# A change to a kernel

A Trainium2 kernel in raw Bass. Each change is traced through the code before it is run; then its result is given, and at the end why.

## The inputs

From the reference program:

~~~python
D_MODEL = 1024
BATCH = 1
SEQ = 512
DEPTH = 2
HEAD_DIM = 64
GRID_W = 64
BLOCK = 128
NA_HEADS = 8
NA_ROW_K = 8
NA_COL_K = 16
SW_Q_HEADS = 8
SW_KV_HEADS = 2
SW_WINDOW = 128
DIFF_HEADS = 4
N_BRANCH = 3
BRANCH_W = 512
D_FF = 2816
ROPE_THETA = 10000.0
EPS = 1e-6
NEG = -1e30
A_W = NA_HEADS * HEAD_DIM
B_QW = SW_Q_HEADS * HEAD_DIM
B_KVW = SW_KV_HEADS * HEAD_DIM
C_QKW = 2 * DIFF_HEADS * HEAD_DIM
C_VW = DIFF_HEADS * 2 * HEAD_DIM
SPLIT_SIZES = (A_W, A_W, A_W, B_QW, B_KVW, B_KVW, C_QKW, C_QKW, C_VW, N_BRANCH * D_MODEL)
IN_COLS = sum(SPLIT_SIZES)
DEPTH_2 = 1
N_META = 16
NEG_INF = -1e30
SWA_WINDOW = 128
SWA_Q_HEADS = 8
SWA_KV_HEADS = 2
SWA_GROUP = SWA_Q_HEADS // SWA_KV_HEADS
FOX_HEADS = 8
LRU_WIDTH = D_MODEL // 2
LRU_BLOCKS = 8
LRU_BLOCK_DIM = LRU_WIDTH // LRU_BLOCKS
CONV_WIDTH = 4
LRU_C = 8.0
REL_BUCKETS = 32
REL_MAX_DIST = 128
D_FF_2 = ((-(-8 * D_MODEL // 3)) + 255) // 256 * 256
IN_COLS_2 = sum(SPLIT_SIZES_2)
_drawn_inputs = setup_inputs
def setup_inputs(seed=0):
    out = dict(first_inputs(seed))
    for name, value in second_inputs(seed + 1).items():
        if name != "x":
            out[name + "_2"] = value
    return out
def setup_inputs(seed=0):
    import zlib
    import numpy as np
    out = dict(_drawn_inputs(seed))
    spreads = {}
    factors = {'sw_sink': 8.0,
     'rel_bias_table_2': 3.363,
     'norm_mix_2': 4.657,
     'swa_sinks_2': 200.0,
     'conv_b_2': 3.486,
     'lru_b_r_2': 32.579,
     'lru_b_i_2': 8.0,
     'norm_ffn_2': 7.299}
    for name, (base, spread) in spreads.items():
        noise = np.random.default_rng([zlib.crc32(name.encode()), seed]).standard_normal(out[name].shape)
        drawn = base * np.exp(spread * noise) if base else spread * noise
        out[name] = __import__('jax').numpy.asarray(drawn.astype(out[name].dtype))
    for name, factor in factors.items():
        out[name] = (out[name] * factor).astype(out[name].dtype)
    return out
~~~

## The kernel

This version passes the check below. Parts that the changes do not touch are left out, as marked.

~~~python
import math
from contextlib import ExitStack
import numpy as np
import concourse.bass as bass
from concourse import mybir
F32 = mybir.dt.float32
F32R = mybir.dt.float32r
ALU = mybir.AluOpType
ACT = mybir.ActivationFunctionType
AX = mybir.AxisListType
MUL, ADD, SUB, MAX, MIN = ALU.mult, ALU.add, ALU.subtract, ALU.max, ALU.min
P = 128
# ... lines 13 to 34 left out
def consts():
# ... lines 36 to 46 left out
    c["mask_b"] = np.where(np.abs(q + P - k) <= 128, 0.0, NEG).astype(f)
    k1 = np.arange(P)[None, :]
    c["mask_t"] = np.where(k1 <= q, 0.0, NEG).astype(f)
# ... lines 50 to 57 left out
def pack(x):
# ... lines 59 to 64 left out
    out["dn"] = np.stack([tiles_t(a) for a in (x["ffn1_w_down"][0], x["ffn2_w_down"][0], x["ffn1_w_down"][1],
                                               x["ffn2_w_down"][1], x["w_ffn_out_2"][0])])
# ... lines 67 to 111 left out
    for t, (q0, k0) in enumerate(((0, 0), (16, 8), (48, 32))):
# ... lines 113 to 116 left out
        np.copyto(out["rpb"][..., 256 * t:256 * t + 256], x["na_rpb"][:, :, dr, np.clip(dc, 0, 30)],
                  where=(kc >= start) & (kc < start + 16))
# ... lines 119 to 126 left out
    bucket = np.where(d < 16, d, np.minimum(16 + (scaled * 16).astype(np.int32), 31))
    dist = d[:, None] + P - np.arange(2 * P)[None, :]
    out["sbias"] = np.full((8, P, 2 * P), NEG, f)
    for i in range(8):
        rows = x["rel_bias_table_2"][bucket[np.clip(dist, 0, P - 1)], i // 2 + 4 * (i % 2)]
        np.copyto(out["sbias"][i], rows, where=(dist >= 0) & (dist < P))
# ... lines 133 to 139 left out
    def up(self, *events):
        self.n += 1
        for event in events:
            self.at[event] = self.n
        return self.handle, 1
# ... lines 145 to 151 left out
    def wait_ge(self, signal, *event):
        if self.counted is None:
            return
        value = self.counted[signal][event]
        if self.passed.get(signal, 0) < value:
            self.passed[signal] = value
            self.e.wait_ge(signal.handle, value)
# ... lines 159 to 304 left out
            mine += [proj("F", "q", 2, 8, [0]), proj("F", "k", 2, 12, [1, 0]), proj("F", "q", 3, 9, [1]), proj("F", "k", 3, 13, [0, 1])]
            mine += [gate(1, m, [m]) for m in range(2)]
            fills[v, "F"] = Fill(mine, [2] * 8 + [3] * 4 + [2] * 6 + [1, 0, 1, 0, 1, 1, 0, 1, 0, 1, 0, 1, 0, 1])
            for m in range(4):
                add(("xc", v, m), win, of(15 + m), 8, ring(6, 2), C2)
            for m in range(2):
                branch(1, m)
            for m in range(4):
                add(("yc", v, m), win, of(19 + m), 8, ring(6), C1)
            for m in range(2, KT):
                gate(1, m, ring(6))
                branch(1, m)
            for m in range(2):
                gate(2, m, ring(6))
            for m in range(KT):
                if m > 1:
                    gate(2, m, ring(6))
                branch(2, m)
        for m in range(KT):
            if v < 6 and m > 4:
                add(("out", v, m), "wout", (l, m), 8, [(2, 0), (1, 5), (3, 4)][m - 5], H2)
            else:
                add(("out", v, m), "wout", (l, m), 8, [(m + 3) % 6 if v < 6 else m % 6], C1)
    return jobs, pieces, cuts, fills
def key_range(i):
    return (0, X0) if i == 0 else (X0 + P * (i - 1), X0 + P * i)
class Units:
    def __init__(self, name, units, lag, per_pair):
        self.name, self.units, self.lag, self.per_pair = name, units, lag, per_pair
        self.n = len(units)
        self.wait = {"B": 5, "C": 3}.get(name, 2)
ATT = {
    "C": Units("C", [(x, j, [1, 2, 3, 4]) for x in range(4) for j in range(1, 5)], 2, 4),
    "B": Units("B", [(x, j, [i for i in (j - 1, j, j + 1) if 1 <= i <= 4]) for x in range(8) for j in range(1, 5)], 3, 8),
    "A": Units("A", [(x, j, [1, 2]) for x in range(8) for j in range(1, 5)], 3, 8),
    "S": Units("S", [(x, j, [j - 1, j]) for x in range(8) for j in range(1, 5)], 3, 8),
    "F": Units("F", [(x, j, list(range(j + 1))) for x in range(8) for j in range(1, 5)], 3, 8),
}
def span_of(st, kts):
    if st == "F":
        return 0, key_range(kts[-1])[1]
    if st == "A":
        return 0, 256
    return key_range(kts[0])[0], key_range(kts[-1])[1]
def head_of(x):
    return x // 2 + 4 * (x % 2)
def build(nc, T, OUT, CUM, VAL):
    JOBS, PIECES, CUTS, FILLS = plan()
    ctx = ExitStack()
    with ctx:
        at = [8320]
        where = {}
        def area(name, size):
            where[name] = at[0]
            at[0] += size
        def sb(name, shape, dt, offset):
            return nc.alloc_sbuf_tensor_at(name, list(shape), dt, offset=offset)
        for name, size in (("h", 8 * TW * 4), ("uh", 18688), ("ul", 18688), ("raw", 4 * 4096),
                           ("split", 4 * 8704), ("tmp", 6 * TW * 4), ("acc", TW * 4), ("rb", 2 * TW * 4),
                           ("small", 1024), ("par", 1216), ("ident", 512), ("ones", 512), ("maskt", 512),
                           ("X", 90368)):
            area(name, size)
        h = sb("h", [P, 8, TW], F32, where["h"])
        uh = sb("uh", [P, 8, 512], F32R, where["uh"])
        ul = sb("ul", [P, 8, 512], F32R, where["ul"])
        y_u = sb("y_u", [P, 8, 512], F32, where["uh"])
        uh6 = sb("uh6", [P, 8, 576], F32R, where["uh"] + 192)
        ul6 = sb("ul6", [P, 8, 576], F32R, where["ul"] + 192)
        y_u5 = sb("y_u5", [P, 8, 576], F32, where["uh"] + 192)
# ... lines 374 to 381 stand in the diff
        small = sb("small", [P, 256], F32, where["small"])
        par = sb("par", [P, NPAR + 64], F32, where["par"])
        ident = sb("ident", [P, P], F32, where["ident"])
        ones = sb("ones", [P, P], F32, where["ones"])
        maskt = sb("maskt", [P, P], F32, where["maskt"])
        X = where["X"]
        assert (X - where["split"]) % 256 == 0
        gx = sb("gx", [P, 6, 2, 512], F32R, X)
        b12 = sb("b12", [P, 1024], F32, X + 16384)
        b21 = sb("b21", [P, 1024], F32, X + 20480)
        XB = X + 24576 + 192
        bh = sb("bh", [P, 7, 1024], F32R, XB)
        bl = sb("bl", [P, 7, 1024], F32R, XB + 28672)
        bf = sb("bf", [P, 7, 1024], F32, XB + 28672)
        ws = sb("ws", [P, 2048], F32, XB + 57344)
        gu = sb("gu", [P, 4, 2, 512], F32R, where["ul"])
        gb = [sb("gb0", [P, 2, 512], F32R, XB - 192), sb("gb1", [P, 2, 512], F32R, XB + 28672 + 64)]
        stk = sb("stk", [P, 12, TW], F32R, X)
        mh = sb("mh", [P, 8, 512], F32R, X)
        ml = sb("ml", [P, 8, 512], F32R, X + 8 * 2048)
        lru = sb("lru", [P, 20, 532], F32, X)
        XV = X + 12 * TW * 4
        V = sb("V", [P, 5, 512], F32, XV)
        PT = sb("PT", [P, 5, 512], F32, XV + 10240)
        XG = XV + 20480
        gates = sb("gates", [P, 2, TW], F32, XG)
        macc = sb("macc", [P, 8, TW], F32, XG + 2 * TW * 4)
        XO = XG + 10 * TW * 4 + 128
        obh = sb("obh", [P, 4, 512], F32R, XO)
        obf = sb("obf", [P, 4, 512], F32, XO)
        obl = sb("obl", [P, 4, 512], F32R, XO + 4 * 2048)
        oblf = sb("oblf", [P, 4, 512], F32, XO + 4 * 2048)
        gate_v = sb("gate_v", [P, TW], F32, XV - 4 * X0)
        gate_p = sb("gate_p", [P, TW], F32, XV + 10240 - 4 * X0)
        stkf = sb("stkf", [P, 12, TW], F32, X)
        XT = XG + 18 * TW * 4
        assert XO + 8 * 2048 <= XT
        tb = sb("tb", [P, 2, 768], F32, XT)
        cos = sb("cos", [P, 512], F32, XT)
        sin = sb("sin", [P, 512], F32, XT + 2048)
        maskb = sb("maskb", [P, 384], F32, XT + 4096)
        sbias = sb("sbias", [P, 2, 256], F32, XT)
        cumb = sb("cumb", [P, 2, TW], F32, XT)
        ci = small[:, 216:256].rearrange("p (j h) -> p j h", h=8)
        cumt = sb("cumt", [8, TW], F32, XT + 4224)
        assert NPAR * 4 + 256 <= 1184 and XT + 6336 <= X + 90368 and XB + 65536 <= X + 90368 and at[0] <= nc.sbuf_usable_end
        PS = ctx.enter_context(nc.psum_tensor("PS", [P, 4096], F32))
        def bank(b, c0=0, c1=512):
# ... lines 430 to 441 stand in the diff
            if c in OPENERS:
                v = [v for v in range(1, 7) if c - OPENERS[c] == first_of(v)][0]
                return (S.mm, "product", v - 1, FT - 1, 7) if ffn_of(v - 1) is not None else (S.dv, "m", v - 1, 7)
            return S.mm, "cut", c - 8 if c - 4 in OPENERS else c - 4
        def u_of(v, part, k, c0, c1):
            if v == 6:
                return (uh6, ul6)[part][:, k, c0:c1]
            return (uh, ul)[part][:, k, c0 - X0:c1 - X0]
        def y_of(v, m, c0=X0, c1=TW):
            return y_u5[:, m, c0:c1] if v == 5 else y_u[:, m, c0 - X0:c1 - X0]
        HB = NPAR
        EPSC, NLAM, SUBG, C8, NC8, EPS4 = NPAR + 48, NPAR + 49, NPAR + 51, NPAR + 53, NPAR + 57, NPAR + 61
        eps, eps4 = par[:, EPSC:EPSC + 1], par[:, EPS4:EPS4 + 1]
        def pcol(name, l, i=0):
            c = PCOLS[name, l] + i
            return par[:, c:c + 1]
        def sm(k, i):
            c = 64 + (k % 8) * 16 + i
            return small[:, c:c + 1]
        GB = [gates[:, 0, :], gates[:, 1, :], gate_v[:, :], gate_p[:, :]] + [stkf[:, i, :] for i in range(8, 12)]
        def gate_buf(v, n, m):
            if (v < 6 and n == 2) or (v == 6 and n == 0):
                return macc[:, m, :]
            if v < 6:
                return GB[m] if n == 1 else [GB[0], GB[1], tmp[:, 2, :], tmp[:, 3, :]][m % 4]
            return gates[:, m % 2, :]
        def pair_slots(p):
            s = 6 * (p % 2)
            return [s, s + 3], [(s + 1, s + 2), (s + 4, s + 5)]
        def slots_of(st, p):
            if st in "CAF":
                return pair_slots(p)
            return [2 * (p % 2), 2 * (p % 2) + 1], ([(4, 5), (6, 7)] if st == "B" else [(8, 9), (10, 11)])
        def pair_of(st, x):
            return (x, None) if st == "C" else (x // 2, x % 2)
        def v_cols(st, x):
            if st in "BS":
                return slice(0, P)
            return slice(P * x, P * x + P) if st == "C" else slice(P * (x // 2), P * (x // 2) + P)
        def tiles(v):
            return [0, 1, 2, 3, 4] if v == 6 else [1, 2, 3, 4]
        def values_banks(v, st):
            if st == "F":
                return {j: 3 + i for i, j in enumerate([4, 1, 2, 3, 0])}
            return {1: 5, 2: 6, 3: 7, 4: 3} if st == "C" else {1: 6, 2: 7, 3: 5, 4: 2}
        def tokens(j):
            q0 = 0 if j == 0 else X0 + P * (j - 1)
            return slice(q0, q0 + P)
        def grid(ap):
            return ap.rearrange("p (r c) -> p r c", c=64)
        def scores_of(st, n, k0, k1):
            if st == "A":
                return tmp[:, n % 4 // 2, 256 * (n % 2) + k0:256 * (n % 2) + k1]
            return tmp[:, n % 3 if st == "C" else n % 4, k0:k1]
        def by_window(ap):
            return ap.rearrange("p (w r c) -> p w r c", r=8, c=16)
        def window(j):
            return [(0, 0, 0), (16, 8, 1), (32, 24, 1), (48, 32, 2)][j - 1]
        def window_values(j, r):
            i = 2 * j + r - 2
            return V[:, i + 1, :] if i < 4 else [PT[:, 1, :], PT[:, 2, :], V[:, 0, :], PT[:, 0, :]][i - 4]
        def cols_of(v):
            return slice(0, TW) if v == 6 else slice(X0, TW)
        def temp_of(tag):
            which, v, st, p = tag
            if st == "C" and p == 1:
                return 1 if which == "q" else 0
            if st == "C":
                return 3 if which == "q" else 4
            if st == "B":
# ... lines 512 to 601 left out
            dv = Signal(ctx.enter_context(nc.semaphore("s_dve_dense")))
# ... lines 603 to 641 left out
        def tensor_program(E):
# ... lines 643 to 1009 left out
            def weighted(v, st, u):
# ... lines 1011 to 1019 left out
                if j == 1:
                    if st == "C":
                        take(b, S.an, "c_out", v, x)
                    else:
                        take(b, S.dv, "ol", v, st, x)
                c = slice(P * (j - 1), P * j)
                if st == "A":
# ... lines 1027 to 1029 left out
                    for r in range(2):
                        i = mm(out, window_values(j, r)[:, vc], PT[:, 3 + r, c], r == 0, r == 1)
                    i.then_inc(*S.pv.up((st, v, u)))
                    return
                for a in kts:
                    i = mm(bank(b, c.start, c.stop), V[:, a, vc], PT[:, a, c], a == kts[0], a == kts[-1])
# ... lines 1036 to 1102 left out
                for m in range(KT):
                    merge(v, 2, m)
                out(v)
            warm()
            for v in range(8):
                if ffn_of(v) is not None:
                    ffn(v)
                elif v == 6:
                    mixer_2(v)
                else:
                    mixer(v)
            sums_half(7, 1)
            spread_half(7, 1)
        def scalar_program(E):
            e, cut = E.e, [0]
            def act(out, in_, f, scale=1.0, **more):
                return e.activation(out, in_, f, scale=scale, **more)
            def ahead(end):
                while cut[0] <= end:
                    c, (src, ready) = cut[0], cut_of(cut[0])
                    E.wait_ge(*ready)
                    if c >= 4:
                        E.wait_ge(*slot_free(c))
                    act(split_of(c, 0, src.shape[1])[0], src, ACT.Copy).then_inc(*S.hi.up(("hi", c)))
                    cut[0] += 1
            def ahead_half(c, i):
                s = slice(512 * i, 512 * i + 512)
                if i:
                    E.wait_ge(S.raw[c], "raw", c)
                else:
                    E.wait_ge(S.first[c], "first", c)
                act(split_of(c, s.start, s.stop)[0], raw[:, c, s], ACT.Copy).then_inc(*S.hi.up(("hi", c, i)))
                cut[0] = c + 1
            def square(kind, v, m, src, scale=1.0, c=None):
                cols = norm_cols(kind, v) if c is None else half(c)
                if m > 3:
                    E.wait_ge(S.dn, "gathered", kind, v, max(1, m - 4))
                act(tmp[:, sq_of(m), cols], src, ACT.Square, scale=scale).then_inc(
                    *S.an.up(("sq", kind, v, m) if c is None else ("sq", kind, v, m, c)))
            def prepare(v, m, c=None):
                cols = cols_of(v) if c is None else half_operand(v, c)
                act(u_of(v, 0, m, cols.start, cols.stop), h[:, m, cols], ACT.Identity, scale=pcol(*PRE[v], m)).then_inc(
                    *S.an.up(*(("uh", v, m, i) for i in ((0, 1) if c is None else (c,)))))
            def root(v):
                a, z = tiles(v)[0], 5
                E.wait_ge(S.dn, "eps")
                E.wait_ge(S.st, "sums", "pre", v)
                act(small[:, 16 + a:16 + z], bank(6, a, z), ACT.Sqrt, scale=1.0 / D, bias=eps).then_inc(
                    *S.an.up(("sd", "pre", v)))
            def root_half(v, c):
                a, z = HALVES[c][0], HALVES[c][1] + 1
                E.wait_ge(S.st, "sums", "post", v, c)
                act(small[:, 20 + a:20 + z], bank(6, a, z), ACT.Sqrt, scale=(1.0 if v == 7 else 4.0) / D,
                    bias=eps if v == 7 else eps4).then_inc(
                    *S.an.up(("sd", "post", v, c)))
            def spread(v):
                E.wait_ge(S.st, "rb", "pre", v)
                act(rb[:, 0, X0:TW], bank(7), ACT.Copy).then_inc(*S.an.up(("rb", "pre", v)))
                if v == 6:
                    E.wait_ge(S.st, "rb0", "pre", v)
                    act(rb[:, 0, 0:X0], bank(6, 64, 80), ACT.Copy).then_inc(*S.an.up(("rb0", "pre", v)))
            def boundary(v):
                held, p0 = held_of(v), first_of(v + 1)
                mixed = ffn_of(v) is None
                def last(job, c):
                    m, o = job.tag[2], bank(job.banks[c], 0, 256)
                    if not mixed:
                        E.wait_ge(S.dv, "ev", job.tag, c)
                        square("post", v, m, y_of(v, m, half(c).start, half(c).stop), 1.0, c)
                        return
# ... lines 1173 to 1179 stand in the diff
                root_half(v, 0)
                for m in range(KT):
                    E.wait_ge(S.dn, "h", v, m, 0)
                    if v == 5:
                        E.wait_ge(S.x[m], "meta", m)
                    prepare(v + 1, m, 0)
                    if m in ((1, 2, 3) if mixed else (2, 3, 4)):
                        last(held[m - (1 if mixed else 2)], 1)
                    if m == (4 if mixed else 5):
                        root_half(v, 1)
                        ahead(p0 + 3)
                for m in range(KT):
                    E.wait_ge(S.dn, "h", v, m, 1)
                    prepare(v + 1, m, 1)
                    if m < 4:
                        square("pre", v + 1, m, h[:, m, cols_of(v + 1)])
                for m in range(4, KT):
                    square("pre", v + 1, m, h[:, m, cols_of(v + 1)])
                ahead(p0 + 5)
            def ffn(v):
                p0 = first_of(v)
                ahead(p0 + 5)
                root(v)
                ahead(p0 + 6)
                spread(v)
                def silu(f, event):
                    z = tmp[:, f % 2, X0:TW]
                    E.wait_ge(S.dv, *event)
                    act(z, z, ACT.Silu).then_inc(*S.aa.up(("silu", v, f)))
                def high_g(f):
                    E.wait_ge(S.dv, "gated", v, f)
                    act(g_tile(f)[0], tmp[:, 2 + f % 2, X0:TW], ACT.Copy).then_inc(*S.aa.up(("gh", v, f)))
                def high(i):
                    E.wait_ge(*made(v, i))
                    act(bh[:, i, :], (b21 if i == 2 else bf[:, i, :])[:, :], ACT.Copy).then_inc(*S.aa.up(("operand", v, i)))
                def copy(f, i, product):
                    b = pair_banks(f)[(0, 1, 0, 3)[i]]
                    E.wait_ge(S.mm, "product", v, f, product)
                    if f > PLAIN:
                        E.wait_ge(S.dv, ("c11", "c22", "c12", "c21")[i], v, f - 1)
                    act(copy_at(i), bank(b, 0, 256), ACT.Copy).then_inc(*S.aa.up(("copy", v, f, i)))
                def silu_plain(f):
                    silu(f, ("ev", ("gate", v, f), 0))
                def part(m, c):
                    job = JOBS["part", v, m, c]
                    ahead(reach(job))
                    if c == 0:
                        E.wait_ge(S.mm, "job", job.tag, 0)
                        act(y_of(v, m), bank(job.banks[0]), ACT.Copy).then_inc(*S.aa.up(("part", job.tag)))
                silu_plain(0)
                silu_plain(1)
                ahead(p0 + 7)
                silu_plain(2)
                high_g(0)
                high_g(1)
                ahead(p0 + 8)
                high_g(2)
                silu_plain(3)
                ahead(p0 + 9)
                high(0)
                ahead(p0 + 10)
                high(2)
                high_g(3)
                ahead(p0 + 11)
                high(1)
                high(4)
                high(3)
                for m in range(KT):
                    part(m, 0)
                    if m == 3:
# ... lines 1250 to 1341 left out
            def values(v, st, before):
# ... lines 1343 to 1346 left out
                for j in tiles(v):
                    r = slice(0, 16 if j == 0 else P)
                    E.wait_ge(S.mm, "vv", v, st, j)
                    if j == 0:
                        E.wait_ge(S.dv, "zero")
                    act((PT if st == "A" else V)[r, j, :], bank(vb[j])[r], ACT.Copy, scale=small[r, 8 + j:9 + j]).then_inc(
                        *S.aa.up(("vv", v, st, j)))
            def values_turned(v, st, before):
# ... lines 1355 to 1357 left out
                act(V[:, 1:5, 0:P], bank(6).rearrange("p (j d) -> p j d", d=P), ACT.Copy).then_inc(
                    *S.aa.up(("vv", v, st, 1)))
                if v == 6:
                    E.wait_ge(S.tp, "vv", v, st, 0)
                    E.wait_ge(S.dv, "zero")
                    act(V[0:16, 0, 0:P], bank(7, 0, P)[0:16], ACT.Copy).then_inc(*S.aa.up(("vv", v, st, 0)))
# ... lines 1364 to 1393 left out
            def turned(v, st, u):
# ... lines 1395 to 1400 left out
                if 0 in kts:
                    b0, c0 = (b, 384) if st == "S" else (2, 0)
                    E.wait_ge(S.tp, "pt" if st == "S" else "pt0", v, st, u)
                    E.wait_ge(S.dv, "zero")
                    act(PT[0:16, 0, P * (j - 1):P * j], bank(b0, c0, c0 + P)[0:16, :], ACT.Copy).then_inc(
# ... lines 1406 to 1411 left out
                act(PT[:, a + to:z + to, P * (j - 1):P * j],
                    bank(b, P * (a - 1), P * (z - 1)).rearrange("p (i q) -> p i q", q=P), ACT.Copy).then_inc(
                    *S.pt.up(("pt", v, st, u)))
            def outputs(v, st, u):
# ... lines 1416 to 1424 left out
                if j == 4:
# ... lines 1426 to 1429 left out
                    act(obh[rows, t, :], bank(b)[rows, :], ACT.Copy).then_inc(*S.an.up(("oh", v, st, x)))
# ... lines 1431 to 1611 left out
            E.wait_ge(S.par, "par")
            for m in range(KT):
                if m in (0, 1, 4, 5):
                    ahead_half(m % 4, m // 4)
                E.wait_ge(S.x[m], "x", m)
                prepare(0, m)
            ahead(2)
            for m in range(4):
                square("pre", 0, m, h[:, m, X0:TW])
            ahead(3)
            for m in range(4, KT):
                square("pre", 0, m, h[:, m, X0:TW])
            for v in range(8):
                if ffn_of(v) is not None:
                    ffn(v)
                elif v == 6:
                    mixer_2(v)
                else:
                    mixer(v)
            finish()
        def vector_program(E):
            e, cut, turned = E.e, [0], {}
            tt, ts, stt = e.tensor_tensor, e.tensor_scalar, e.scalar_tensor_tensor
            def ahead(end):
                while cut[0] <= end:
                    c, (src, _) = cut[0], cut_of(cut[0])
                    n = src.shape[1]
                    E.wait_ge(S.hi, "hi", c)
                    hi, lo = split_of(c, 0, n)
                    tt(lo, src, hi, SUB).then_inc(*S.lo.up(("lo", c)))
                    cut[0] += 1
            def ahead_half(c, i):
                s = slice(512 * i, 512 * i + 512)
                E.wait_ge(S.hi, "hi", c, i)
                hi, lo = split_of(c, s.start, s.stop)
                tt(lo, raw[:, c, s], hi, SUB).then_inc(*S.lo.up(("lo", c, i), *([("lo", c)] if i else [])))
                cut[0] = c + 1
            def gather(kind, v, m, c=None):
                if m == 0:
                    return
                cols = norm_cols(kind, v) if c is None else half(c)
                mine = () if c is None else (c,)
                E.wait_ge(S.an, "sq", kind, v, m, *mine)
                n = NORMS.index((kind, v))
                if m == 1 and n:
                    k = NORMS[n - 1]
                    E.wait_ge(S.st, "sums", *k, *((1,) if k[0] == "post" else ()))
                if m > 1:
                    E.wait_ge(S.dn, "gathered", kind, v, m - 1, *(mine if m == 6 else ()))
                events = [("gathered", kind, v, m, *mine)]
                if m == 6 and kind == "post":
                    events += [("acc", kind, v, i) for i in ((0, 1) if c is None else (c,))]
                elif m == 7:
                    events += [("acc", kind, v)]
                tt(acc[:, cols], tmp[:, 2, cols] if m == 1 else acc[:, cols], tmp[:, sq_of(m), cols], ADD).then_inc(
                    *S.dn.up(*events))
            def low(v, m, c=None):
                cols = cols_of(v) if c is None else half_operand(v, c)
                E.wait_ge(S.an, "uh", v, m, c or 0)
                a, z = cols.start, cols.stop
                stt(u_of(v, 1, m, a, z), h[:, m, cols], pcol(*PRE[v], m), u_of(v, 0, m, a, z), MUL, SUB).then_inc(
                    *S.dn.up(*(("u", v, m, i) for i in ((0, 1) if c is None else (c,)))))
            def rstd(v):
                j0 = tiles(v)[0]
                E.wait_ge(S.an, "sd", "pre", v)
                e.reciprocal(small[:, 8 + j0:13], small[:, 16 + j0:21]).then_inc(*S.dn.up(("rt", "pre", v)))
            def rstd_half(v, c):
                a, z = HALVES[c][0], HALVES[c][1] + 1
                E.wait_ge(S.an, "sd", "post", v, c)
                e.reciprocal(small[:, 24 + a:24 + z], small[:, 20 + a:20 + z]).then_inc(*S.dn.up(("rt", "post", v, c)))
# ... lines 1682 to 1688 stand in the diff
                    if job is not held[0]:
                        gather("post", v, job.tag[2] - 1, 0)
                rstd_half(v, 0)
                for c in range(2):
                    cols = half(c)
                    for m in range(KT + 1):
                        if c == 0 and not mixed and m in (2, 3, 4):
                            add_part(held[m - 2], 1)
                        if c == 0 and m == (4 if mixed else 5):
                            for job in held[:-1]:
                                gather("post", v, job.tag[2], 1)
                        elif c == 0 and m == (6 if mixed else 7):
                            rstd_half(v, 1)
                        if m < KT:
                            E.wait_ge(S.st, "rb", "post", v, c)
                            late = c if m in [job.tag[2] for job in held] else 0
                            if mixed:
                                E.wait_ge(S.aa, "y", v, m, late)
                            else:
                                E.wait_ge(S.dv, "ev", ("dn", v, m), late)
                            if m > 1:
                                E.wait_ge(S.dn, "h", v, m - 2, c)
                            r = tmp[:, m % 2, cols]
                            stt(r, y_of(v, m, cols.start, cols.stop), pcol(*POST[v], m), spread_bank(c), MUL, MUL).then_inc(
                                *S.dn.up(("res", v, m, c)))
                            E.wait_ge(S.dn, "res", v, m, c)
                            tt(h[:, m, cols], h[:, m, cols], r, ADD).then_inc(*S.dn.up(("h", v, m, c)))
                        if m:
                            low(v + 1, m - 1, c)
                ahead(p0 + 3)
                for m in range(1, KT):
                    gather("pre", v + 1, m)
                ahead(p0 + 5)
            def add_part(job, c=0):
                _, v, m = job.tag[:3]
                c0, cn = job.chunks[c]
                E.wait_ge(S.mm, "job", job.tag, c)
                if job.kind == "dn":
                    E.wait_ge(S.dv, "ev", ("part", v, m, 2), 0)
                    if v == 7:
                        E.wait_ge(S.dv, "both", m)
                elif job.tag[3] == 1:
                    E.wait_ge(S.aa, "part", ("part", v, m, 0))
                else:
                    E.wait_ge(S.dv, "ev", ("part", v, m, 1), 0)
                last = job.kind == "dn" and v == 7
                y = h[:, m, c0:c0 + cn] if last else y_of(v, m, c0, c0 + cn)
                i = tt(y, bank(job.banks[c], 0, cn), y, ADD)
                if last:
                    i.then_inc(*S.dn.up(("wr", v, m, c)))
                else:
                    i.then_inc(*S.dv.up(("ev", job.tag, c)))
            def both(m):
                E.wait_ge(S.dv, "ev", ("part", 7, m, 2), 0)
                tt(h[:, m, X0:TW], h[:, m, X0:TW], y_of(7, m), ADD).then_inc(*S.dv.up(("both", m)))
            def evacuate(job, v, only=None):
                kind, tag = job.kind, job.tag
                for c, (c0, cn) in enumerate(job.chunks):
                    if only not in (None, c):
                        continue
                    ps, r = bank(job.banks[c], 0, cn), rb[:, 0, c0:c0 + cn]
                    E.wait_ge(S.mm, "job", tag, c)
                    E.wait_ge(S.an, "rb", "pre", v)
                    if v == 6:
                        E.wait_ge(S.an, "rb0", "pre", v)
                    if kind == "q":
                        i = stt(tmp[:, temp_of(tag), c0:c0 + cn], ps, 0.125, r, MUL, MUL)
                    elif kind == "k":
                        i = tt(tmp[:, temp_of(tag), c0:c0 + cn], ps, r, MUL)
                    elif kind == "t":
# ... lines 1759 to 1777 left out
            def ffn(v):
                order = [JOBS[a, v, f] for f in range(PLAIN) for a in ("gate", "up")]
                p0 = first_of(v)
                ahead(p0 + 6)
# ... lines 1782 to 1786 left out
                def up(job):
                    f = job.tag[2]
                    E.wait_ge(S.mm, "job", job.tag, 0)
                    E.wait_ge(S.pl, "z", v, f)
                    if f > 1:
                        E.wait_ge(S.dv, "g", v, f - 2)
                    tt(tmp[:, 2 + f % 2, X0:TW], bank(job.banks[0]), tmp[:, f % 2, X0:TW], MUL).then_inc(
                        *S.dv.up(("ev", job.tag, 0), ("gated", v, f)))
# ... lines 1795 to 1872 left out
                ahead(p0 + 7)
                low_g(0)
                low_g(1)
                ahead(p0 + 8)
# ... lines 1877 to 1882 left out
                ahead(p0 + 9)
                scaled(6)
                scaled(7)
                ahead(p0 + 10)
# ... lines 1887 to 1889 left out
                ahead(p0 + 11)
# ... lines 1891 to 1976 left out
            def lambdas():
# ... lines 1978 to 1984 left out
                e.tensor_reduce(small[:, 0:4].rearrange("p (l a) -> p l a", l=2), pr, AX.X, ADD).then_inc(*S.dn.up(("lv",)))
# ... lines 1986 to 2085 left out
            def maximum(v, st, n):
                x, j, kts = ATT[st].units[n]
                if st == "C":
                    for s in range(2):
                        k = 2 * n + s
                        E.wait_ge(S.sc, st, v, n, s)
                        e.tensor_reduce(sm(k, 1), bank((2, 4, 5)[k % 3]), AX.X, MAX, negate=True).then_inc(
# ... lines 2093 to 2103 left out
                if st == "F":
# ... lines 2105 to 2112 left out
                    e.tensor_reduce(sm(n, 1), ee, AX.X, MAX, negate=True).then_inc(*S.sx.up(("ng", v, st, n)))
# ... lines 2114 to 2156 left out
            def rest(v, st, u):
                x, j, kts = ATT[st].units[u]
                t, rows = x // 2, slice(64 * (x % 2), 64 * (x % 2) + 64)
                if j == 4:
                    b = 3 if st == "F" else (3, 2)[x % 2]
                    E.wait_ge(S.an, "oh", v, st, x)
                    tt(obl[rows, t, :], bank(b)[rows], obh[rows, t, :], SUB).then_inc(
                        *S.dv.up(("ol", v, st, x), *([("ob", v, BRANCH[st], t)] if x % 2 else [])))
# ... lines 2165 to 2243 left out
                E.wait_ge(S.dv, "c_l2", v)
                stt(small[:, 32:48], small[:, 192:208], P * 1e-6, small[:, 32:48], MUL, ADD).then_inc(*S.dv.up(("c_var", v)))
                E.wait_ge(S.an, "c_sd", v)
                e.reciprocal(small[:, 32:48], small[:, 32:48]).then_inc(*S.dv.up(("c_rt", v)))
                def diagonal(x):
                    E.wait_ge(S.dv, "c_rt", v)
                    if x > 1:
                        E.wait_ge(S.st, "c_n", v, x - 2)
                    for j in range(4):
                        i = ts(tmp[:, x % 2, X0 + P * j:X0 + P * j + P], ident[:, :], small[:, 32 + 4 * x + j:33 + 4 * x + j],
                               None, MUL)
                    i.then_inc(*S.dv.up(("c_diag", v, x)))
                def scale(x):
                    E.wait_ge(S.st, "c_n", v, x)
                    E.wait_ge(S.an, "c_out", v, x)
                    stt(GB[4 + x][:, X0:TW], obf[:, x, :], par[:, SUBG + layer_of(v):SUBG + layer_of(v) + 1],
                        bank(6 + (x + 1) % 2), MUL, MUL).then_inc(*S.dv.up(("c_n", v, x)))
                def low_c(x):
                    E.wait_ge(S.an, "c_oh", v, x)
                    tt(obl[:, x, :], GB[4 + x][:, X0:TW], obh[:, x, :], SUB).then_inc(*S.dv.up(("ob", v, 2, x)))
                diagonal(0)
                diagonal(1)
                k, q = ("k", v, "B", 0), ("q", v, "B", 0)
                late = [q, ("t", v, "B"), ("g", v, 1, 0), ("g", v, 1, 1)]
                rope(JOBS[k], v)
                for x in range(4):
                    ahead(reach(JOBS[late[x]]))
                    if x == 1:
                        stack(k)
                    if x == 0:
                        rope(JOBS[q], v)
                    else:
                        evacuate(JOBS[late[x]], v)
                    if x == 2:
                        stack(q)
                    for y in ((0,), (1,), (2, 3), ())[x]:
                        scale(y)
                        if y < 2:
                            diagonal(y + 2)
                        if y:
                            low_c(y - 1)
                low_c(3)
                for m in range(KT):
                    merge(v, 2, m)
                for kc in range(4):
                    ahead(reach(JOBS["v", v, "A", kc]))
                attention(v, "B", FILLS[v, "B"])
                q, k = ("q", v, "A", 0), ("k", v, "A", 0)
                ahead(reach(JOBS[q]))
                evacuate(JOBS[q], v)
                ahead(reach(JOBS[k]))
                evacuate(JOBS[k], v)
                stack(q)
                for m in range(KT):
                    merge(v, 1, m)
                    if m == 0:
                        stack(k)
                attention(v, "A", FILLS[v, "A"])
                for m in range(KT):
                    merge(v, 0, m)
                out(v)
            def cumulate():
                z = tmp[0:8, 0, :]
                ones_, b = cumb[0:8, 0, :], cumb[0:8, 1, :]
                E.wait_ge(S.dv, "ev", ("fl", 6), 1)
                c = PCOLS["foxb", 2]
                ts(z, z, par[0:8, c:c + 1], None, ADD).then_inc(*S.dn.up(("fl",)))
                E.wait_ge(S.dn, "fl")
                yield from log_sigmoid("cum", z, ones_, b, acc[0:8, :], tmp[0:8, 1, :], z)
                e.memset(ones_, 1.0).then_inc(*S.dn.up(("fl1",)))
# ... lines 2314 to 2322 stand in the diff
                evacuate(JOBS[q], v)
                ahead(reach(JOBS["g", v, 0, 1]))
# ... lines 2325 to 2330 stand in the diff
                evacuate(JOBS["g", v, 0, 2], v)
                evacuate(JOBS["t", v, "S"], v)
                attention(v, "S", FILLS[v, "S"])
                E.wait_ge(S.tp, "pt", v, "S", 31)
                ahead(reach(JOBS["fl", v]))
                evacuate(JOBS["fl", v], v)
                side = cumulate()
                next(side)
                for p in range(2):
                    q, k = ("q", v, "F", p), ("k", v, "F", p)
                    ahead(reach(JOBS[q]))
                    evacuate(JOBS[q], v)
                    next(side)
                    if p:
                        stack(("k", v, "F", 0))
                    ahead(reach(JOBS[k]))
                    stack(q)
                    evacuate(JOBS[k], v)
                    next(side, None)
                ahead(reach(JOBS["v", v, "F", 0]))
                stack(k)
                for kc in range(1, 4):
                    next(side, None)
                    ahead(reach(JOBS["v", v, "F", kc]))
                for _ in side:
                    pass
                attention(v, "F", FILLS[v, "F"])
                E.wait_ge(S.pv, "F", v, 31)
                e.memset(lru[:, 0:4, 0:3], 0.0).then_inc(*S.dv.up(("pad",)))
                def convolve(m):
                    cw, cv = PCOLS["convw", 2], lru[:, 4 + m, 0:TW]
                    E.wait_ge(S.dv, "pad")
                    E.wait_ge(S.dv, "ev", ("xc", v, m), 1)
                    ts(cv, lru[:, m, 0:TW], par[:, cw + m:cw + m + 1], pcol("convb", 2, m), MUL, ADD).then_inc(
                        *S.dv.up(("conv", m, 0)))
                    for i in range(1, 4):
                        E.wait_ge(S.dv, "conv", m, i - 1)
                        stt(cv, lru[:, m, i:i + TW], par[:, cw + 4 * i + m:cw + 4 * i + m + 1], cv, MUL, ADD).then_inc(
                            *S.dv.up(("conv", m, i), *([("conv", m)] if i == 3 else [])))
                for m in range(4):
                    ahead(reach(JOBS["xc", v, m]))
                    evacuate(JOBS["xc", v, m], v)
                    if m:
                        convolve(m - 1)
                convolve(3)
                merge(v, 1, 0)
                merge(v, 1, 1)
                def room(m):
                    E.wait_ge(S.aa, "decay", m)
                    tt(tmp[:, m, :], lru[:, 8 + m, 0:TW], lru[:, 8 + m, 0:TW], MUL).then_inc(*S.dv.up(("a2", m)))
                    E.wait_ge(S.dv, "a2", m)
                    stt(tmp[:, m, :], tmp[:, m, :], 1.0, lru[:, m, 0:TW], ADD, MUL).then_inc(*S.dv.up(("room", m)))
                def scan(m):
                    E.wait_ge(S.aa, "room", m)
                    E.wait_ge(S.pl, "gated", m)
                    tt(tmp[:, m, :], tmp[:, m, :], lru[:, 12 + m, 0:TW], MUL).then_inc(*S.dv.up(("in", m)))
                    E.wait_ge(S.dv, "in", m)
                    e.tensor_tensor_scan(lru[:, 12 + m, 0:TW], lru[:, 8 + m, 0:TW], tmp[:, m, :], 0.0, MUL, ADD).then_inc(
                        *S.dv.up(("scan", m)))
                def gelu(m, step):
                    b, y = tmp[:, 4 + m % 2, X0:TW], lru[:, 4 + m, X0:TW]
                    if step == 1:
                        job = JOBS["yc", v, m]
                        E.wait_ge(S.st, "lg", m, 1, 1)
                        E.wait_ge(S.pl, "gated", m)
                        evacuate(job, v)
                        E.wait_ge(S.dv, "ev", job.tag, 0)
                        tt(b, y, y, MUL).then_inc(*S.dv.up(("gelu", m, "y2")))
                        E.wait_ge(S.dv, "gelu", m, "y2")
                        ts(b, b, 0.044715, 1.0, MUL, ADD).then_inc(*S.dv.up(("gelu", m, "c")))
# ... lines 2401 to 2601 left out
        def sync_program(E):
# ... lines 2603 to 2626 left out
            def values_out(v):
                for j in range(1, 5):
                    E.wait_ge(S.aa, "vv", v, "A", j)
                    e.dma_start(VAL[P * (j - 1):P * j, :], PT[:, j, :]).then_inc(*S.vw.land(("values", v)))
# ... lines 2631 to 2726 left out
~~~

## The check

Each version is built for the chip and then run in the instruction-level simulator with its race detector on. The run must end, and the outputs must be finite and agree with the reference within bounds. A version can fail by a data race, a semaphore race, a deadlock, NaN or inf, wrong values, a read of memory that it has not written, or a refusal by the build. The simulator fills memory that was never written with NaN and refuses most reads of bytes that still belong to an earlier tile.

## Change 1, to the kernel above

~~~diff
--- before.py
+++ after.py
@@ -374,8 +374,8 @@
         raw = sb("raw", [P, 4, 1024], F32, where["raw"])
         wh = sb("wh", [P, 4, 1088], F32R, where["split"])
         wl = sb("wl", [P, 4, 1088], F32R, where["split"] + 4 * 4352)
-        oh = sb("oh", [P, 3, 1088], F32R, where["X"] + 57600)
-        ol = sb("ol", [P, 3, 1088], F32R, where["X"] + 57600 + 3 * 4352)
+        oh = sb("oh", [P, 4, 1088], F32R, where["X"] + 32768)
+        ol = sb("ol", [P, 4, 1088], F32R, where["X"] + 57600)
         tmp = sb("tmp", [P, 6, TW], F32, where["tmp"])
         acc = sb("acc", [P, TW], F32, where["acc"])
         rb = sb("rb", [P, 2, TW], F32, where["rb"])
@@ -430,12 +430,13 @@
             return PS[:, 512 * b + c0:512 * b + c1]
         def first_of(v):
             return min(j.first for j in JOBS.values() if j.tag[1] == v)
-        OPENERS = {first_of(v) + i: i for v in range(1, 7) for i in range(3)}
+        OPENERS = {first_of(v) + i: i for v in range(1, 7) for i in range(4)}
         HALVED = {j.first for j in JOBS.values() if j.chunks == H2}
         HALVED |= {j.first for j in JOBS.values() if j.kind == "pair" and (j.tag[2] == PLAIN or j.tag[2] - 1 in PART_AT)}
         def split_of(c, a, z):
             if c in OPENERS:
-                return oh[:, OPENERS[c], 16 + a:16 + z], ol[:, OPENERS[c], 16 + a:16 + z]
+                o = 0 if OPENERS[c] > 2 else 16
+                return oh[:, OPENERS[c], o + a:o + z], ol[:, OPENERS[c], o + a:o + z]
             o = 16 if c in HALVED else 0
             return wh[:, c % 4, o + a:o + z], wl[:, c % 4, o + a:o + z]
         def slot_free(c):
@@ -1173,7 +1174,7 @@
                     E.wait_ge(S.mm, "job", job.tag, c)
                     square("post", v, m, o, 0.5, c)
                     act(y_of(v, m, half(c).start, half(c).stop), o, ACT.Copy).then_inc(*S.aa.up(("y", v, m, c)))
-                ahead(p0 + 2)
+                ahead(p0 + 3)
                 act(small[:, 48:49], eps, ACT.Sqrt)
                 for job in held:
                     last(job, 0)
@@ -1682,7 +1683,7 @@
             def boundary(v):
                 held, p0 = held_of(v), first_of(v + 1)
                 mixed = ffn_of(v) is None
-                ahead(p0 + 2)
+                ahead(p0 + 3)
                 for job in held:
                     if not mixed:
                         add_part(job, 0)
@@ -2314,9 +2315,6 @@
                 E.wait_ge(S.dn, "fl1")
                 e.tensor_tensor_scan(cumt[:, :], ones_, z, 0.0, MUL, ADD).then_inc(*S.dv.up(("cum",)))
             def mixer_2(v):
-                E.wait_ge(S.mm, "job", ("dn", 5, 7), 1)
-                e.memset(V[:, 0, :], 0.0)
-                e.memset(PT[:, 0, :], 0.0).then_inc(*S.dv.up(("zero",)))
                 rstd(v)
                 k, q = ("k", v, "S", 0), ("q", v, "S", 0)
                 evacuate(JOBS[k], v)
@@ -2325,6 +2323,8 @@
                 stack(k)
                 ahead(reach(JOBS["g", v, 0, 2]))
                 evacuate(JOBS["g", v, 0, 0], v)
+                e.memset(V[:, 0, :], 0.0)
+                e.memset(PT[:, 0, :], 0.0).then_inc(*S.dv.up(("zero",)))
                 stack(q)
                 evacuate(JOBS["g", v, 0, 1], v)
                 ahead(reach(JOBS["t", v, "S"]))
~~~

### Trace

1. The diff in order.
 - Hunk 1: `oh` and `ol` grow from 3 to 4 slots; `oh` moves from X+57600 to X+32768, and `ol` moves from X+70656 to X+57600.
 - Hunk 2: `OPENERS` covers four cuts per v. `split_of` gives slot 3 column offset 0 and the others 16. `slot_free` reads `OPENERS` too.
 - Hunks 3 and 4: the first `ahead` in both boundaries (ScalarE, VectorE) goes to `p0 + 3`.
 - Hunks 5 and 6: in `mixer_2` the wait on `("dn", 5, 7), 1` goes, and the memsets of `V[:, 0]` and `PT[:, 0]` with the `zero` increment move behind `evacuate` of gate (0, 0).

2. Bytes relative to X, with TW = 528 (X0 = 16; 2112 bytes per row).
 - Mixer: `stk` 0–25344, `V` 25344–35584, `PT` 35584–45824, `gates` 45824–50048, `macc` 50048–66944, `obh` 67072–75264, `obl` to 83456, `XT` from 83840. `mh` and `ml` fill 0–32768.
 - FFN: `gx` 0–16384+8192 = 24576, `gb0` 24576–28672, `bh` 24768–53440, `bl`/`bf` 53440–82112, `gb1` 53504–57600, `ws` 82112–90304.
 - New `oh` is 32768–50176 and new `ol` is 57600–75008. `oh` lies after `ml` and `gb0` and before `gb1`; `ol` starts where `gb1` ends. Nothing grows past X+90368.

3. Index bounds. A slot is 1088 columns; 16 + 1024 = 1040 fits, and 0 + 1024 fits. Slot 3 of `oh` starts at 32768 + 13056 = 45824 and with offset 0 ends at 49920. So it covers `gates` and never reaches `macc` at 50048. With `split_of` shared by the ScalarE and VectorE writers, both use the same offset. Element alignment holds. The printed lines attach no rule to offset 0.

4. Does `slot_free` stay right? For c = p0+3, now an opener, the wait becomes `product` or `m` of v-1. For c = p0+7, c-4 is an opener, so the wait is `cut` p0-1. The `wh` slot (p0+7) % 4 was last held by p0-1, because p0+3 went to `oh`. p0+4 to p0+6 already used c-8, and p0+8 waits for cut p0+4, its real predecessor. The ring count agrees.

5. Opener after an FFN (v = 1, 3, 4, 6). `oh` now overlays `bh`, whose last PE read is product (FT-1, 7), exactly the wait returned. The Trainium skill (TensorE page) states that matmuls complete in program order, so earlier products are finished too. Are the down projections still reading gated tiles here? Yes, possibly, but those in X are `gx`, `gb0` and `gb1`, and step 2 shows none overlaps. `ol` moves within `bl`, and its writer waits on `hi`, which follows that same product wait. Closed.

6. Opener after a mixer (v = 2, 5). The wait is `(S.dv, "m", v - 1, 7)`. `oh` now overlays the end of `V`, all of `PT`, and `gates`. `merge(v, 0, m)` is the last merge loop and uses `GB[0]`, `GB[1]` and tmp rows as gate buffers; event m = 7 comes after its last trip. The weighted-sum matmuls that read `V` and `PT` precede the branch output that this merge consumes. The body of `merge` is left out, so whether `m` is signalled after the gate read rests on its name. `values_out` reads `PT` by DMA for the A branch; its values return through VAL before the weighted sums, although the read-back lines are left out. `ol` on `macc` and `obh` is written by VectorE after its own merges. No fault is shown.

7. Reuse of the region in the FFN that follows. `bh` newly collides with `oh`, so who writes it before PE finishes cut p0+3? `high(0)` on ScalarE follows `silu_plain(3)`, which waits for `("ev", ("gate", v, 3), 0)`, that is the seventh plain job. Up 1, the fourth job, finished before it. `high(i)` is also behind `ahead(p0 + 9)`, which waits for cut p0+5. VectorE `scaled(6)` follows `ahead(p0 + 9)`, hence the same cut through `hi`. Any GPSIMD or DMA write of `bf` over `ol` slot 3 (70656–74752) is in left-out lines; no printed line shows one early.

8. Reuse in the mixers. `stack` stays below 25344. `V` copies wait on the values products, issued after the openers. Evacuated gates go to `macc` or `GB` only after their own PE job. In v = 6, gate (0, 0) writes 50048–52160 and gate (0, 1) 52160–54272, clear of `oh` (49920 used) and of `ol` (57600). `macc[:, 3]`, 56384–58496, reaches `ol` slot 0, but gate (0, 3) completes after the opener jobs.

9. The moved memsets. `PT[:, 0]` is 35584–37632. It overlaps used slot 0 (32832–36928) and used slot 1 (37184–41280). At its old place the memset could have overwritten live weights. At the new place VectorE has passed `evacuate(JOBS[k])`, `evacuate(JOBS[q])` and `evacuate` of gate (0, 0), each doing `E.wait_ge(S.mm, "job", tag, c)` on all chunks. The order k, q, g is suggested by the evacuation and `reach` sequence; the plan lines for S are left out. Under that order the readers of slots 0 and 1 are done.

10. Is the removed wait missed? `V[:, 0]` is 25344–27392, inside `gb0`, read by the down projection of v = 5. The waits of step 9 are on later PE jobs on the same semaphore, so they imply `("dn", 5, 7)`. This closes by PE order.

11. Who waits on `zero`? ScalarE, in `values`, in `values_turned` and in `turned`, each for tile 0. The S value turn needs job `t`, which VectorE evacuates after the memsets. The memsets need only gate (0, 0) and `rb`, `rb0`, none of which is behind `zero`. The table of counts comes from `up`, so moving the increment renumbers it. `stack(q)` behind the memset touches `stk`, below 25344. No cycle.

12. Can the longer `ahead(p0 + 3)` block? ScalarE needs raw cut p0+3, whose ring row was held by p0-1. Both engines split cuts in sequence and have passed p0-1 before reaching p0. Formerly p0+3 waited for PE to finish cut p0-1; now it waits for an earlier product or merge. VectorE waits for `hi` p0+3, which ScalarE issues before its own `last` calls. The later `ahead(p0 + 3)` calls become empty loops. No cycle.

13. Weighing. The riskiest new access is the memset of `PT[:, 0]` over opener slots 0 and 1; `evacuate(JOBS["g", v, 0, 0], v)` ahead of it closes it. The remaining doubt is left-out writers over `ol` slot 3 and the body of `merge`. No printed line yields a fault, so the forecast is a pass.

Verdict before the run: it passes the check (chance of passing: 80 in 100).

### Result

The version passed the check. It also gave the right result on a Trainium2 chip.

## Why change 1 passed

A near version failed with a data race:

~~~text
RaceCondition: Single-core race (core 0)
WRITE(PT_84) without proper synchronization with prior op READ(oh_59) which is PE instruction #14737, but this WRITE is only synchronized with PE instructions through #14713.
Prior Instruction I-16816 :  PE Matmult out=[dt.float32@PS_set+1280:[[4096, 128], [1, 256]]] in=[dt.float32r@ul6_54_set+272:[[4608, 128], [1, 256]], dt.float32r@oh_59_set+1104:[[4352, 128], [1, 128]]] start_tensor_calc=False stop_tensor_calc=False tile_size=(128, 128) tile_position=(0, 0) 
Current Instruction I-34894 : DVE Memset out=[dt.float32@PT_84_set:[[2560, 128], [1, 512]]] mode=Const constant=0  update:S[s_dve_dense]++1
~~~

From that version to this one:

~~~diff
--- before.py
+++ after.py
@@ -2316,7 +2316,4 @@
                 e.tensor_tensor_scan(cumt[:, :], ones_, z, 0.0, MUL, ADD).then_inc(*S.dv.up(("cum",)))
             def mixer_2(v):
-                E.wait_ge(S.mm, "job", ("dn", 5, 7), 1)
-                e.memset(V[:, 0, :], 0.0)
-                e.memset(PT[:, 0, :], 0.0).then_inc(*S.dv.up(("zero",)))
                 rstd(v)
                 k, q = ("k", v, "S", 0), ("q", v, "S", 0)
@@ -2327,4 +2324,6 @@
                 ahead(reach(JOBS["g", v, 0, 2]))
                 evacuate(JOBS["g", v, 0, 0], v)
+                e.memset(V[:, 0, :], 0.0)
+                e.memset(PT[:, 0, :], 0.0).then_inc(*S.dv.up(("zero",)))
                 stack(q)
                 evacuate(JOBS["g", v, 0, 1], v)
~~~

The easiest place to break is the memset of `PT[:, 0, :]` at X+35584 to X+37632. `oh`, now at X+32768, places opener slots 0 and 1 under it: used bytes X+32832 to X+36928 and X+37184 to X+41280. Before the change `oh` began at X+57600, clear of `PT`.

The near version kept the memset first in `mixer_2`, behind only `E.wait_ge(S.mm, "job", ("dn", 5, 7), 1)`. That wait covers the previous pass, not the new openers. Its message shows that the memset was not ordered after all their reads: the DVE memset of `PT_84` is synchronized through PE #14713, while PE #14737 reads `oh_59` at element 1104 = 1088 + 16, the start of slot 1's weights (X+37184).

Here the memsets follow `evacuate` of k, q and gate (0, 0). Each contains `E.wait_ge(S.mm, "job", tag, c)` for every chunk, so VectorE writes only after those PE jobs. The same later waits replace the removed one for `V[:, 0, :]`. That the covered jobs are the last readers of slots 0 and 1 rests on left-out plan lines, and the passing run supports it.

The deciding rule, that a write needs a semaphore wait covering earlier readers on another engine, comes from the message and the skill's overview page. The `zero` signal moves with the memset, before its users wait.

The trace in hindsight. Step 9 decided it: it placed the old memset on slots 0 and 1, and the near version's message confirms for slot 1, the only read it names, that the memset was not ordered after that read.

Step 11 is false in "The memsets need only gate (0, 0) and `rb`, `rb0`": VectorE first passes `rstd(v)`, the evacuations of k and q, `stack(k)` and two `ahead` calls, with their waits.

Steps 6, 7 and 9 rested partly on left-out lines: the body of `merge`, possible early writers of `bf`, and the order of the S jobs. Step 7 also assumed that cut p0+3 belongs to up 1. Step 10 took the reader of `gb0` as the down projection. The pass shows no race there in the simulator, and the chip gave the right result.

To carry over. When a weight buffer is moved onto memory that a later stage clears, check that the clear waits on the last matmul reading the new tenant, since a wait chosen for the old tenant may be too early.
